# A change to a kernel

A Trainium2 kernel in Tile. Each change is traced through the code before it is run; then its result is given, and at the end why.

## The inputs

From the reference program:

~~~python
D_MODEL = 2048
BATCH = 1
SEQ = 256
DEPTH = 2
N_A_LAYERS = DEPTH // 2
N_B_LAYERS = DEPTH - N_A_LAYERS
CHUNK = 128
A_WIDTH = D_MODEL
A_GROUPS = 8
A_GROUP_DIM = A_WIDTH // A_GROUPS
HEAD_DIM = 64
N_Q_HEADS = D_MODEL // HEAD_DIM
N_KV_HEADS = 4
Q_PER_KV = N_Q_HEADS // N_KV_HEADS
WINDOW = 128
ROPE_THETA = 10000.0
D_FF = 4 * D_MODEL
LN_EPS = 1e-5
DEEPNORM_ALPHA = (2.0 * DEPTH) ** 0.25
DEEPNORM_BETA = (8.0 * DEPTH) ** -0.25
kernel_name = "yoco_sgu_swa_sink_deepnorm_trunk"
_drawn_inputs = setup_inputs
def setup_inputs(seed: int = 0) -> dict:
    key = jax.random.key(seed)
    ks = jax.random.split(key, 20)
    f32 = jnp.float32
    def nrm(k, shape, scale):
        return jax.random.normal(k, shape, f32) * scale
    x = jax.random.normal(ks[0], (BATCH, SEQ, D_MODEL), f32)
    a_w_in = nrm(ks[1], (N_A_LAYERS, D_MODEL, 2 * A_WIDTH), D_MODEL ** -0.5)
    a_b_in = nrm(ks[2], (N_A_LAYERS, 2 * A_WIDTH), 0.02)
    a_ln_v_g = 1.0 + nrm(ks[3], (N_A_LAYERS, A_WIDTH), 0.02)
    a_ln_v_b = nrm(ks[4], (N_A_LAYERS, A_WIDTH), 0.02)
    a_w_s = nrm(ks[5], (N_A_LAYERS, A_GROUPS, CHUNK, CHUNK), CHUNK ** -0.5)
    a_b_s = 1.0 + nrm(ks[6], (N_A_LAYERS, A_GROUPS, CHUNK), 0.1)
    a_w_out = nrm(ks[7], (N_A_LAYERS, A_WIDTH, D_MODEL), DEEPNORM_BETA * A_WIDTH ** -0.5)
    w_k = nrm(ks[8], (D_MODEL, N_KV_HEADS * HEAD_DIM), D_MODEL ** -0.5)
    w_v = nrm(ks[9], (D_MODEL, N_KV_HEADS * HEAD_DIM), DEEPNORM_BETA * D_MODEL ** -0.5)
    kv_w = jnp.concatenate([w_k, w_v], axis=-1)
    kv_b = nrm(ks[10], (2 * N_KV_HEADS * HEAD_DIM,), 0.02)
    b_w_q = nrm(ks[11], (N_B_LAYERS, D_MODEL, N_Q_HEADS * HEAD_DIM), D_MODEL ** -0.5)
    b_b_q = nrm(ks[12], (N_B_LAYERS, N_Q_HEADS * HEAD_DIM), 0.02)
    b_sinks = nrm(ks[13], (N_B_LAYERS, N_Q_HEADS), 1.0)
    b_w_o = nrm(ks[14], (N_B_LAYERS, N_Q_HEADS * HEAD_DIM, D_MODEL),
                DEEPNORM_BETA * (N_Q_HEADS * HEAD_DIM) ** -0.5)
    mlp_w_up = nrm(ks[15], (DEPTH, D_MODEL, D_FF), DEEPNORM_BETA * D_MODEL ** -0.5)
    mlp_w_down = nrm(ks[16], (DEPTH, D_FF, D_MODEL), DEEPNORM_BETA * D_FF ** -0.5)
    ln_g = 1.0 + nrm(ks[17], (DEPTH, 2, D_MODEL), 0.02)
    ln_b = nrm(ks[18], (DEPTH, 2, D_MODEL), 0.02)
    return {"x": x, "a_w_in": a_w_in, "a_b_in": a_b_in, "a_ln_v_g": a_ln_v_g,
            "a_ln_v_b": a_ln_v_b, "a_w_s": a_w_s, "a_b_s": a_b_s, "a_w_out": a_w_out,
            "kv_w": kv_w, "kv_b": kv_b, "b_w_q": b_w_q, "b_b_q": b_b_q,
            "b_sinks": b_sinks, "b_w_o": b_w_o, "mlp_w_up": mlp_w_up,
            "mlp_w_down": mlp_w_down, "ln_g": ln_g, "ln_b": ln_b}
def setup_inputs(seed=0):
    import zlib
    import numpy as np
    out = dict(_drawn_inputs(seed))
    spreads = {}
    factors = {'a_b_in': 8.0,
     'a_ln_v_g': 31.234,
     'a_ln_v_b': 31.882,
     'kv_b': 7.821,
     'b_b_q': 64.0,
     'b_sinks': 8.0,
     'a_b_s': 3.63,
     'b_w_q': 2.919}
    for name, (base, spread) in spreads.items():
        noise = np.random.default_rng([zlib.crc32(name.encode()), seed]).standard_normal(out[name].shape)
        drawn = base * np.exp(spread * noise) if base else spread * noise
        out[name] = __import__('jax').numpy.asarray(drawn.astype(out[name].dtype))
    for name, factor in factors.items():
        out[name] = (out[name] * factor).astype(out[name].dtype)
    return out
~~~

## The kernel

This version passes the check below.

~~~python
from contextlib import ExitStack
import numpy as np
import concourse.bass as bass
import concourse.tile as tile
from concourse import mybir
from concourse._compat import with_exitstack
from concourse.masks import make_identity
F32 = mybir.dt.float32
F32R = mybir.dt.float32r
AF = mybir.ActivationFunctionType
ALU = mybir.AluOpType
AX = mybir.AxisListType
P = 128
S = 256
NT = S // P
D = 2048
NK = D // P
DFF = 4 * D
NFC = DFF // D
HD = 64
NQH = D // HD
NKV = 4
QPK = NQH // NKV
NG = 8
ALPHA = 4.0 ** 0.25
EPS = 1e-5
NEG = -3.0e38
TILE = 1024
RAW_AHEAD = 3
SPLIT_AHEAD = 3
class Weights:
    def __init__(self, nc, pool, tiles):
        self.nc, self.pool, self.tiles = nc, pool, tiles
        self.raw, self.parts = {}, {}
        self.n_raw = self.n_split = self.n_used = 0
    def ahead(self, n_raw, n_split):
        nc = self.nc
        while self.n_split < min(n_split, len(self.tiles)):
            self._load(self.n_split + 1)
            raw = self.raw.pop(self.n_split)
            hi = self.pool.tile([P, TILE], F32R, tag="w_hi", bufs=SPLIT_AHEAD + 1, name="w_hi")
            lo = self.pool.tile([P, TILE], F32R, tag="w_lo", bufs=SPLIT_AHEAD + 1, name="w_lo")
            nc.scalar.copy(out=hi, in_=raw)
            nc.vector.tensor_tensor(out=lo, in0=raw, in1=hi.bitcast(F32), op=ALU.subtract)
            self.parts[self.n_split] = (hi, lo)
            self.n_split += 1
        self._load(n_raw)
    def _load(self, n):
        while self.n_raw < min(n, len(self.tiles)):
            raw = self.pool.tile([P, TILE], F32, tag="w_raw", bufs=RAW_AHEAD + 1, name="w_raw")
            self.nc.sync.dma_start(out=raw, in_=self.tiles[self.n_raw])
            self.raw[self.n_raw] = raw
            self.n_raw += 1
    def get(self):
        n = self.n_used
        self.n_used += 1
        self.ahead(n + 1 + RAW_AHEAD, n + 1 + SPLIT_AHEAD)
        return self.parts.pop(n)
@with_exitstack
def trunk(ctx: ExitStack, tc: tile.TileContext, t, out):
    nc = tc.nc
    const = ctx.enter_context(tc.tile_pool(name="const", bufs=1))
    wpool = ctx.enter_context(tc.tile_pool(name="wpool", bufs=1))
    big = ctx.enter_context(tc.tile_pool(name="big", bufs=1))
    bc = ctx.enter_context(tc.tile_pool(name="bc", bufs=2))
    work = ctx.enter_context(tc.tile_pool(name="work", bufs=2))
    small = ctx.enter_context(tc.tile_pool(name="small", bufs=2))
    psum = ctx.enter_context(tc.tile_pool(name="psum", bufs=2, space=bass.MemoryType.PSUM))
    def tiles_of(name):
        w = t[name]
        return [w[i] for i in range(w.shape[0])]
    weights = Weights(nc, wpool, [
        x for name in ("win_v", "win_u", "wout", "up0", "down0", "kv", "wq", "wo", "up1", "down1")
        for x in ([] if name.startswith("down") else
                  mlp_order(tiles_of(name), tiles_of("down" + name[2:])) if name.startswith("up") else
                  tiles_of(name))
    ])
    ident = const.tile([P, P], F32, name="ident")
    make_identity(nc, ident)
    half = const.tile([P, 1], F32, name="half")
    nc.gpsimd.memset(half, -0.5)
    def load_const(name, shape, eng=None):
        c = const.tile(shape, F32, name=f"c_{name}")
        (eng or nc.gpsimd).dma_start(out=c, in_=t[name])
        return c
    def load_wide(name):
        c = bc.tile([P, D], F32, tag="wide", name=f"b_{name}")
        nc.gpsimd.dma_start(out=c, in_=t[name].partition_broadcast(P))
        return c
    def split(dst_hi, dst_lo, src):
        nc.scalar.copy(out=dst_hi, in_=src)
        nc.vector.tensor_tensor(out=dst_lo, in0=src, in1=dst_hi.bitcast(F32), op=ALU.subtract)
    def rows_product(stat, fillers=None):
        ps = psum.tile([P, NT, 512], F32, tag="mm", name="ps_r")
        for i in range(NK // 2):
            hi, lo = weights.get()
            for j in range(2):
                k = 2 * i + j
                wh, wl = hi[:, j * 512:(j + 1) * 512], lo[:, j * 512:(j + 1) * 512]
                for tok in range(NT):
                    xh = stat[:, k, tok * P:(tok + 1) * P]
                    xl = stat[:, k, S + tok * P:S + (tok + 1) * P]
                    first, last = k == 0, k == NK - 1
                    nc.tensor.matmul(out=ps[:, tok, :], lhsT=xh, rhs=wh, start=first, stop=False)
                    nc.tensor.matmul(out=ps[:, tok, :], lhsT=xh, rhs=wl, start=False, stop=False)
                    nc.tensor.matmul(out=ps[:, tok, :], lhsT=xl, rhs=wh, start=False, stop=last)
            if fillers is not None:
                fillers(i)
        return ps
    def cols_product(stat, fillers=None):
        ps = psum.tile([P, 2, 2 * S], F32, tag="mm", name="ps_c")
        for i in range(NK // 4):
            hi, lo = weights.get()
            for j in range(4):
                k = 4 * i + j
                for b in range(2):
                    w = slice(j * 256 + b * P, j * 256 + (b + 1) * P)
                    first, last = k == 0, k == NK - 1
                    def high():
                        nc.tensor.matmul(out=ps[:, b, :], lhsT=hi[:, w], rhs=stat[:, k, :],
                                         start=first, stop=last)
                    def low():
                        nc.tensor.matmul(out=ps[:, b, 0:S], lhsT=lo[:, w], rhs=stat[:, k, 0:S],
                                         start=False, stop=False)
                    if last:
                        low()
                        high()
                    else:
                        high()
                        low()
            if fillers is not None:
                fillers(i)
        return ps
    def gather_halves(ps, bias=None):
        part = work.tile([P, 2, S], F32, tag="part", name="part")
        if bias is None:
            nc.scalar.copy(out=part, in_=ps[:, :, S:])
        else:
            for b in range(2):
                nc.scalar.activation(out=part[:, b, :], in_=ps[:, b, S:], func=AF.Identity,
                                     bias=bias[:, b:b + 1])
        full = work.tile([P, 2, S], F32, tag="full", name="full")
        nc.vector.tensor_tensor(out=full, in0=ps[:, :, 0:S], in1=part, op=ALU.add)
        return full
    def stats_tile():
        return small.tile([P, NT, 4, 6], F32, tag="stats", name="stats")
    def moments(stats, tok):
        mv = small.tile([P, 2], F32, tag="mv", bufs=4, name="mv")
        nc.vector.bn_aggr(out=mv, in_=stats[:, tok])
        ve = small.tile([P, 1], F32, tag="ve", bufs=4, name="ve")
        nc.vector.tensor_scalar(out=ve, in0=mv[:, 1:2], scalar1=EPS, scalar2=None, op0=ALU.add)
        rstd = small.tile([P, 1], F32, tag="rstd", bufs=4, name="rstd")
        nc.gpsimd.tensor_tensor(out=rstd, in0=ve, in1=half, op=ALU.pow)
        return mv[:, 0:1], rstd
    def norm_transposed(acc, stats, g, b, xT):
        ms = [moments(stats, tok) for tok in range(NT)]
        for q in range(4):
            pt = psum.tile([P, 4, S], F32, tag="aux", name="pt")
            for tok in range(NT):
                mu, rstd = ms[tok]
                a = acc[:, tok, q * 512:(q + 1) * 512]
                nc.vector.tensor_scalar(out=a, in0=a, scalar1=mu, scalar2=rstd,
                                        op0=ALU.subtract, op1=ALU.mult)
                for k in range(4):
                    nc.tensor.transpose(out=pt[:, k, tok * P:(tok + 1) * P],
                                        in_=a[:, k * P:(k + 1) * P], identity=ident)
            for h in range(2):
                f = work.tile([P, 2, S], F32, tag="full", name="f")
                for k in range(2):
                    kk = 4 * q + 2 * h + k
                    nc.vector.tensor_scalar(out=f[:, k, :], in0=pt[:, 2 * h + k, :],
                                            scalar1=g[:, kk:kk + 1], scalar2=b[:, kk:kk + 1],
                                            op0=ALU.mult, op1=ALU.add)
                kk = slice(4 * q + 2 * h, 4 * q + 2 * h + 2)
                split(xT[:, kk, 0:S], xT[:, kk, S:], f)
    def norm_rows(x, g, b):
        for q in range(4):
            s = slice(q * 512, (q + 1) * 512)
            wide = [P, NT, 512]
            nc.vector.tensor_tensor(out=x[:, :, s], in0=x[:, :, s],
                                    in1=g[:, s].unsqueeze(1).to_broadcast(wide), op=ALU.mult)
            nc.vector.tensor_tensor(out=x[:, :, s], in0=x[:, :, s],
                                    in1=b[:, s].unsqueeze(1).to_broadcast(wide), op=ALU.add)
    def residual(acc, ps, n, stats, scale):
        s = slice(n * 512, (n + 1) * 512)
        for tok in range(NT):
            nc.vector.scalar_tensor_tensor(out=acc[:, tok, s], in0=acc[:, tok, s], scalar=scale,
                                           in1=ps[:, tok, :], op0=ALU.mult, op1=ALU.add)
            if stats is not None:
                nc.vector.bn_stats(out=stats[:, tok, n, :], in_=acc[:, tok, s])
    def mlp(x, xT, g0, b0):
        stats = stats_tile()
        for fc in range(NFC):
            hT = big.tile([P, NK, 2 * S], F32R, tag="hT", name="hT")
            for c in range(NK // 2):
                ps = cols_product(xT)
                full = gather_halves(ps)
                nc.vector.scalar_tensor_tensor(out=full, in0=full, scalar=0.0, in1=full,
                                               op0=ALU.max, op1=ALU.mult)
                split(hT[:, 2 * c:2 * c + 2, 0:S], hT[:, 2 * c:2 * c + 2, S:], full)
                if fc == 0 and c == 1:
                    norm_rows(x, g0, b0)
            for n in range(4):
                ps = rows_product(hT)
                residual(x, ps, n, stats if fc == NFC - 1 else None, ALPHA if fc == 0 else 1.0)
        return stats
    x = big.tile([P, NT, D], F32, tag="xa", name="x")
    xT = big.tile([P, NK, 2 * S], F32R, tag="xT", name="xT")
    ln_c = load_const("ln_c", [P, 6, NK])
    with tc.tile_pool(name="gating", bufs=1) as gp:
        raw = gp.tile([P, NK, S], F32, tag="uT", name="raw")
        for q in range(8):
            s = slice(2 * q, 2 * q + 2)
            (nc.scalar if q % 2 else nc.gpsimd).dma_start(out=raw[:, s, :], in_=t["xT"][:, s, :])
            if q == 0:
                weights.ahead(2, 1)
            split(xT[:, s, 0:S], xT[:, s, S:], raw[:, s, :])
        bv = []
        for n in range(4):
            bv.append(gp.tile([P, 512], F32, tag="bv", bufs=2, name="bv"))
            nc.gpsimd.dma_start(out=bv[n], in_=t["b_in_v"][:, n * 512:(n + 1) * 512].partition_broadcast(P))
        lnv_g = load_wide("lnv_g")
        lnv_b = load_wide("lnv_b")
        bu = gp.tile([P, NK], F32, name="bu")
        nc.gpsimd.dma_start(out=bu, in_=t["b_in_u"])
        bs = gp.tile([P, NG * P], F32, name="bs")
        nc.gpsimd.dma_start(out=bs, in_=t["b_s"].partition_broadcast(P))
        wsT = gp.tile([P, NG, P], F32, name="wsT")
        nc.gpsimd.dma_start(out=wsT, in_=t["w_sT"])
        nc.gpsimd.affine_select(out=wsT, in_=wsT, compare_op=ALU.is_ge, fill=0.0, base=0,
                                pattern=[[0, NG], [1, P]], channel_multiplier=-1)
        nc.gpsimd.dma_start(out=x, in_=t["x"].rearrange("(b p) d -> p b d", p=P))
        v = gp.tile([P, NT, D], F32, name="v")
        vstats = stats_tile()
        for n in range(4):
            ps = rows_product(xT)
            s = slice(n * 512, (n + 1) * 512)
            for tok in range(NT):
                tmp = work.tile([P, 512], F32, tag="part", name="tmp")
                nc.vector.tensor_tensor(out=tmp, in0=ps[:, tok, :], in1=bv[n], op=ALU.add)
                nc.scalar.activation(out=v[:, tok, s], in_=tmp, func=AF.Gelu)
                nc.vector.bn_stats(out=vstats[:, tok, n, :], in_=v[:, tok, s])
        def norm_v():
            for tok in range(NT):
                mu, rstd = moments(vstats, tok)
                for q in range(4):
                    s = slice(q * 512, (q + 1) * 512)
                    nc.vector.scalar_tensor_tensor(out=v[:, tok, s], in0=v[:, tok, s], scalar=mu,
                                                   in1=lnv_g[:, s], op0=ALU.subtract, op1=ALU.mult)
                    nc.vector.scalar_tensor_tensor(out=v[:, tok, s], in0=v[:, tok, s], scalar=rstd,
                                                   in1=lnv_b[:, s], op0=ALU.mult, op1=ALU.add)
        uT = gp.tile([P, NK, S], F32, tag="uT", name="uT")
        yT = big.tile([P, NK, 2 * S], F32R, tag="hT", name="yT")
        def gate(g):
            ps = psum.tile([P, 2, NT, P], F32, tag="aux", name="ps_g")
            for b in range(2):
                for c in range(NT):
                    d = (2 * g + b) * P
                    nc.tensor.matmul(out=ps[:, b, c, :], lhsT=v[:, c, d:d + P], rhs=wsT[:, g, :],
                                     start=True, stop=True)
            sg = work.tile([P, 2 * NT, P], F32, tag="part", name="sg")
            nc.vector.tensor_tensor(
                out=sg, in0=ps.rearrange("p b c i -> p (b c) i"),
                in1=bs[:, g * P:(g + 1) * P].unsqueeze(1).to_broadcast([P, 2 * NT, P]), op=ALU.add)
            y = work.tile([P, 2, S], F32, tag="full", name="y")
            nc.vector.tensor_tensor(out=y, in0=sg.rearrange("p (b c) i -> p b (c i)", b=2),
                                    in1=uT[:, 2 * g:2 * g + 2, :], op=ALU.mult)
            split(yT[:, 2 * g:2 * g + 2, 0:S], yT[:, 2 * g:2 * g + 2, S:], y)
        for c in range(NK // 2):
            ps = cols_product(xT)
            full = gather_halves(ps)
            for b in range(2):
                kk = 2 * c + b
                nc.scalar.activation(out=uT[:, kk, :], in_=full[:, b, :], func=AF.Gelu,
                                     bias=bu[:, kk:kk + 1])
            if c == 0:
                norm_v()
            if c >= 2:
                gate(c - 2)
        gate(6)
        gate(7)
    stats = stats_tile()
    g0, b0 = load_wide("ln_g00"), load_wide("ln_b00")
    for n in range(4):
        residual(x, rows_product(yT), n, stats, ALPHA)
    xT = big.tile([P, NK, 2 * S], F32R, tag="xT", name="xT1")
    norm_transposed(x, stats, ln_c[:, 0], ln_c[:, 1], xT)
    stats = mlp(x, xT, g0, b0)
    g0, b0 = load_wide("ln_g01"), load_wide("ln_b01")
    xT = big.tile([P, NK, 2 * S], F32R, tag="xT", name="xT2")
    norm_transposed(x, stats, ln_c[:, 2], ln_c[:, 3], xT)
    with tc.tile_pool(name="attn", bufs=2) as attn:
        cos = attn.tile([P, S], F32, bufs=1, name="cos")
        nc.gpsimd.dma_start(out=cos, in_=t["cos"])
        sin = attn.tile([P, S], F32, bufs=1, name="sin")
        nc.gpsimd.dma_start(out=sin, in_=t["sin"])
        bk = attn.tile([P, 2], F32, bufs=1, name="bk")
        nc.gpsimd.dma_start(out=bk, in_=t["b_k"])
        bq = attn.tile([P, NK], F32, bufs=1, name="bq")
        nc.gpsimd.dma_start(out=bq, in_=t["b_q"])
        bvv = attn.tile([P, NKV * HD], F32, bufs=1, name="bvv")
        nc.gpsimd.dma_start(out=bvv, in_=t["b_v"].partition_broadcast(P))
        sink = attn.tile([P, NQH], F32, bufs=1, name="sink")
        nc.gpsimd.dma_start(out=sink, in_=t["sinks"].partition_broadcast(P))
        mask = attn.tile([P, 2 * P], F32, bufs=1, name="mask")
        nc.gpsimd.memset(mask, 0.0)
        nc.gpsimd.affine_select(out=mask, in_=mask, compare_op=ALU.is_gt, fill=NEG, base=0,
                                pattern=[[1, 2 * P]], channel_multiplier=-1)
        nc.gpsimd.affine_select(out=mask, in_=mask, compare_op=ALU.is_ge, fill=NEG, base=P,
                                pattern=[[-1, 2 * P]], channel_multiplier=1)
        def rope(ps, bias, out_, scale):
            full = gather_halves(ps, bias)
            swap = attn.tile([P, 2, S], F32, tag="swap", name="swap")
            for q in range(4):
                src, dst = slice((q ^ 1) * 32, (q ^ 1) * 32 + 32), slice(q * 32, q * 32 + 32)
                if q % 2:
                    nc.scalar.copy(out=swap[dst], in_=full[src])
                else:
                    nc.vector.tensor_copy(out=swap[dst], in_=full[src])
            both = [P, 2, S]
            for a, table in ((full, cos), (swap, sin)):
                nc.vector.scalar_tensor_tensor(out=a, in0=a, scalar=scale,
                                               in1=table.unsqueeze(1).to_broadcast(both),
                                               op0=ALU.mult, op1=ALU.mult)
            nc.vector.tensor_tensor(out=out_, in0=full, in1=swap, op=ALU.add)
        kr = attn.tile([P, 2, S], F32, bufs=1, name="kr")
        rope(cols_product(xT), bk, kr, 1.0)
        kT = attn.tile([P, NKV, S], F32, bufs=1, name="kT")
        for g in range(NKV):
            src = kr[(g % 2) * HD:(g % 2 + 1) * HD, g // 2, :]
            nc.vector.tensor_copy(out=kT[0:HD, g, :], in_=src)
            nc.scalar.copy(out=kT[HD:P, g, :], in_=src)
        ps = psum.tile([P, NT, 512], F32, tag="mm", name="ps_v")
        for i in range(NK // 4):
            hi, lo = weights.get()
            for j in range(4):
                k = 4 * i + j
                wh, wl = hi[:, j * 256:(j + 1) * 256], lo[:, j * 256:(j + 1) * 256]
                for tok in range(NT):
                    o = ps[:, tok, 0:256]
                    xh = xT[:, k, tok * P:(tok + 1) * P]
                    xl = xT[:, k, S + tok * P:S + (tok + 1) * P]
                    first, last = k == 0, k == NK - 1
                    nc.tensor.matmul(out=o, lhsT=xh, rhs=wh, start=first, stop=False)
                    nc.tensor.matmul(out=o, lhsT=xh, rhs=wl, start=False, stop=False)
                    nc.tensor.matmul(out=o, lhsT=xl, rhs=wh, start=False, stop=last)
        vv = attn.tile([P, NT, NKV * HD], F32, bufs=1, name="vv")
        nc.vector.tensor_tensor(out=vv, in0=ps[:, :, 0:256],
                                in1=bvv.unsqueeze(1).to_broadcast([P, NT, NKV * HD]), op=ALU.add)
        oT = big.tile([P, NK, 2 * S], F32R, tag="hT", name="oT")
        def attention(g, qT):
            units = [(0, 0, 8, 1), (1, 0, 4, 2), (1, 4, 4, 2)]
            st = {}
            def scores(u):
                n, h0, nh, nb = units[u]
                sc = psum.tile([P, 1024], F32, tag="aux", name="sc")
                w = nb * P
                for h in range(h0, h0 + nh):
                    r = slice((h % 2) * HD, (h % 2 + 1) * HD)
                    i = (h % 2) * (nh // 2) + (h - h0) // 2
                    nc.tensor.matmul(out=sc[:, i * w:(i + 1) * w],
                                     lhsT=qT[r, h // 2, n * P:(n + 1) * P], rhs=kT[r, g, 0:w],
                                     start=True, stop=True)
                p = attn.tile([P, nh, w], F32, tag="p", name="p")
                m = mask[:, 2 * P - w:].unsqueeze(1).to_broadcast([P, nh, w])
                nc.vector.tensor_tensor(out=p, in0=sc.rearrange("p (h k) -> p h k", h=nh), in1=m,
                                        op=ALU.add)
                sk = sink[:, g * QPK + h0:g * QPK + h0 + nh].rearrange("p (j r) -> p r j", r=2)
                top = small.tile([P, nh], F32, tag="top", bufs=3, name="top")
                nc.vector.reduce_max(out=top, in_=p, axis=AX.X)
                top2 = top.rearrange("p (r j) -> p r j", r=2)
                nc.vector.tensor_tensor(out=top2, in0=top2, in1=sk, op=ALU.max)
                es = small.tile([P, nh], F32, tag="es", bufs=3, name="es")
                nc.vector.tensor_tensor(out=es.rearrange("p (r j) -> p r j", r=2), in0=sk, in1=top2,
                                        op=ALU.subtract)
                nc.vector.tensor_scalar(out=top, in0=top, scalar1=-1.0, scalar2=None, op0=ALU.mult)
                den = small.tile([P, nh], F32, tag="den", bufs=3, name="den")
                for i in range(nh):
                    nc.scalar.activation(out=p[:, i, :], in_=p[:, i, :], func=AF.Exp,
                                         bias=top[:, i:i + 1], accum_out=den[:, i:i + 1])
                nc.scalar.activation(out=es, in_=es, func=AF.Exp)
                rinv = small.tile([P, nh], F32, tag="rinv", bufs=3, name="rinv")
                nc.vector.tensor_tensor(out=rinv, in0=den, in1=es, op=ALU.add)
                nc.vector.reciprocal(out=rinv, in_=rinv)
                st["p", u], st["rinv", u] = p, rinv
            def flip(u):
                n, h0, nh, nb = units[u]
                p = st["p", u]
                ps = psum.tile([P, 8, P], F32, tag="aux", name="ps_p")
                for i in range(nh):
                    for b in range(nb):
                        nc.tensor.transpose(out=ps[:, i * nb + b, :], in_=p[:, i, b * P:(b + 1) * P],
                                            identity=ident)
                pT = attn.tile([P, 8, P], F32, tag="pT", name="pT")
                nc.scalar.copy(out=pT[:, 0:4, :], in_=ps[:, 0:4, :])
                nc.vector.tensor_copy(out=pT[:, 4:8, :], in_=ps[:, 4:8, :])
                st["pT", u] = pT
            def values(u):
                n, h0, nh, nb = units[u]
                pT = st["pT", u]
                if h0 == 0:
                    st["o", n] = attn.tile([P, QPK, HD], F32, tag="o", name="o")
                ps = psum.tile([P, nh, HD], F32, tag="aux", name="ps_o")
                for h in range(nh):
                    i = (h % 2) * (nh // 2) + h // 2
                    for b in range(nb):
                        nc.tensor.matmul(out=ps[:, h, :], lhsT=pT[:, i * nb + b, :],
                                         rhs=vv[:, b, g * HD:(g + 1) * HD],
                                         start=b == 0, stop=b == nb - 1)
                r = st["rinv", u].rearrange("p (r j) -> p j r", r=2)
                nc.vector.tensor_tensor(
                    out=st["o", n][:, h0:h0 + nh, :].rearrange("p (j r) d -> p j r d", r=2),
                    in0=ps.rearrange("p (j r) d -> p j r d", r=2),
                    in1=r.unsqueeze(3).to_broadcast([P, nh // 2, 2, HD]), op=ALU.mult)
            def turn(n):
                ps = psum.tile([P, 4, P], F32, tag="aux", name="ps_t")
                o = st["o", n].rearrange("p h d -> p (h d)")
                for b in range(4):
                    nc.tensor.transpose(out=ps[:, b, :], in_=o[:, b * P:(b + 1) * P], identity=ident)
                s = slice(n * P, (n + 1) * P)
                split(oT[:, 4 * g:4 * g + 4, s], oT[:, 4 * g:4 * g + 4, S + n * P:S + (n + 1) * P], ps)
            return [lambda: scores(0), lambda: scores(1), lambda: flip(0), lambda: scores(2),
                    lambda: values(0), lambda: flip(1), lambda: turn(0), lambda: values(1),
                    lambda: flip(2), lambda: values(2), lambda: turn(1)]
        steps = []
        def do_step(_):
            for _ in range(2):
                if steps:
                    steps.pop(0)()
        for g in range(NKV):
            qT = attn.tile([P, 4, S], F32, tag="qT", name="qT")
            for c in range(2):
                ps = cols_product(xT, do_step)
                rope(ps, bq[:, 4 * g + 2 * c:4 * g + 2 * c + 2], qT[:, 2 * c:2 * c + 2, :], HD ** -0.5)
            while steps:
                steps.pop(0)()
            if g == 0:
                norm_rows(x, g0, b0)
            steps = attention(g, qT)
        stats = stats_tile()
        g0, b0 = load_wide("ln_g10"), load_wide("ln_b10")
        for n in range(4):
            residual(x, rows_product(oT, do_step if n == 0 else None), n, stats, ALPHA)
    xT = big.tile([P, NK, 2 * S], F32R, tag="xT", name="xT3")
    norm_transposed(x, stats, ln_c[:, 4], ln_c[:, 5], xT)
    stats = mlp(x, xT, g0, b0)
    g0, b0 = load_wide("ln_g11"), load_wide("ln_b11")
    for tok in range(NT):
        mu, rstd = moments(stats, tok)
        for q in range(4):
            s = slice(q * 512, (q + 1) * 512)
            a = x[:, tok, s]
            nc.vector.scalar_tensor_tensor(out=a, in0=a, scalar=mu, in1=g0[:, s],
                                           op0=ALU.subtract, op1=ALU.mult)
            nc.vector.scalar_tensor_tensor(out=a, in0=a, scalar=rstd, in1=b0[:, s],
                                           op0=ALU.mult, op1=ALU.add)
            nc.sync.dma_start(out=out[tok * P:(tok + 1) * P, s], in_=a)
def mlp_order(up, down):
    n_up, n_down = len(up) // NFC, len(down) // NFC
    order = []
    for fc in range(NFC):
        order += up[fc * n_up:(fc + 1) * n_up] + down[fc * n_down:(fc + 1) * n_down]
    return order
def row_tiles(w):
    k, n = w.shape
    return w.reshape(k // 256, 2, P, n // 512, 512).transpose(3, 0, 2, 1, 4).reshape(-1, P, TILE)
def col_tiles(w):
    k, n = w.shape
    return w.reshape(k // 512, 4, P, n // 256, 256).transpose(3, 0, 2, 1, 4).reshape(-1, P, TILE)
def by_partition(v):
    return v.reshape(-1, P).T
def tables():
    f32 = np.float32
    freq = f32(10000.0) ** (-np.arange(0, HD, 2, dtype=f32) / f32(HD))
    ang = np.arange(S, dtype=f32)[:, None] * freq[None, :]
    cos, sin = np.cos(ang).T, np.sin(ang).T
    return np.concatenate([cos] * 4).astype(f32), np.concatenate([-sin, sin] * 2).astype(f32)
def layout(i):
    a = {k: np.asarray(v) for k, v in i.items()}
    x = a["x"][0]
    d = {"x": x, "xT": x.reshape(S, NK, P).transpose(2, 1, 0)}
    d["win_v"], d["win_u"] = row_tiles(a["a_w_in"][0][:, D:]), col_tiles(a["a_w_in"][0][:, :D])
    d["wout"] = row_tiles(a["a_w_out"][0])
    kv, kb = a["kv_w"], NKV * HD
    d["kv"] = np.concatenate([col_tiles(kv[:, :kb]), col_tiles(kv[:, kb:])])
    d["wq"], d["wo"] = col_tiles(a["b_w_q"][0]), row_tiles(a["b_w_o"][0])
    for l in range(2):
        d[f"up{l}"] = col_tiles(a["mlp_w_up"][l])
        d[f"down{l}"] = np.concatenate(
            [row_tiles(a["mlp_w_down"][l][fc * D:(fc + 1) * D]) for fc in range(NFC)])
    d["b_in_v"], d["b_in_u"] = a["a_b_in"][:, D:], by_partition(a["a_b_in"][0, :D])
    d["lnv_g"], d["lnv_b"] = a["a_ln_v_g"], a["a_ln_v_b"]
    d["b_s"] = a["a_b_s"].reshape(1, NG * P)
    d["w_sT"] = a["a_w_s"][0].transpose(2, 0, 1)
    g, b = a["ln_g"], a["ln_b"]
    d["ln_c"] = np.stack([by_partition(v) for v in (g[0, 0], b[0, 0], g[0, 1], b[0, 1], g[1, 0], b[1, 0])], 1)
    for l in range(2):
        for s in range(2):
            d[f"ln_g{l}{s}"], d[f"ln_b{l}{s}"] = g[l, s][None], b[l, s][None]
    d["cos"], d["sin"] = tables()
    d["b_k"], d["b_v"] = by_partition(a["kv_b"][:kb]), a["kv_b"][None, kb:]
    d["b_q"] = by_partition(a["b_b_q"][0])
    d["sinks"] = a["b_sinks"]
    return {k: np.ascontiguousarray(v) for k, v in d.items()}
def kernel(**inputs):
    import concourse.bacc as bacc
    from concourse.bass_utils import run_bass_kernel_spmd
    arrays = layout(inputs)
    nc = bacc.Bacc("TRN2", target_bir_lowering=False, num_devices=1)
    t = {k: nc.dram_tensor(f"in_{k}", v.shape, mybir.dt.from_np(v.dtype), kind="ExternalInput").ap()
         for k, v in arrays.items()}
    out = nc.dram_tensor("out", (S, D), F32, kind="ExternalOutput").ap()
    with tile.TileContext(nc) as tc:
        trunk(tc, t, out)
    r = run_bass_kernel_spmd(nc, [{f"in_{k}": v for k, v in arrays.items()}], core_ids=[0])
    return r.results[0]["out"].reshape(1, S, D)
~~~

## The check

Each version is built for the chip and then run in the instruction-level simulator with its race detector on. The run must end, and the outputs must be finite and agree with the reference within bounds. A version can fail by a data race, a semaphore race, a deadlock, NaN or inf, wrong values, a read of memory that it has not written, or a refusal by the build. The simulator fills memory that was never written with NaN and refuses most reads of bytes that still belong to an earlier tile. Tile gives a tile its slot at its first write; tiles of one tag take their slots in the order in which the code first writes them, while other ready work may be reordered; a deadlock over slots is found when the kernel is built.

## Change 1, to the kernel above

~~~diff
--- before.py
+++ after.py
@@ -29,28 +29,38 @@
 RAW_AHEAD = 3
 SPLIT_AHEAD = 3
 class Weights:
-    def __init__(self, nc, pool, tiles):
-        self.nc, self.pool, self.tiles = nc, pool, tiles
+    def __init__(self, tc, pool, tiles):
+        self.tc, self.nc, self.pool, self.tiles = tc, tc.nc, pool, tiles
+        self.others = []
         self.raw, self.parts = {}, {}
         self.n_raw = self.n_split = self.n_used = 0
     def ahead(self, n_raw, n_split):
         nc = self.nc
         while self.n_split < min(n_split, len(self.tiles)):
-            self._load(self.n_split + 1)
+            self.load(self.n_split + 1)
             raw = self.raw.pop(self.n_split)
             hi = self.pool.tile([P, TILE], F32R, tag="w_hi", bufs=SPLIT_AHEAD + 1, name="w_hi")
             lo = self.pool.tile([P, TILE], F32R, tag="w_lo", bufs=SPLIT_AHEAD + 1, name="w_lo")
-            nc.scalar.copy(out=hi, in_=raw)
-            nc.vector.tensor_tensor(out=lo, in0=raw, in1=hi.bitcast(F32), op=ALU.subtract)
+            for s in self.pieces(self.n_split):
+                nc.scalar.copy(out=hi[:, s], in_=raw[:, s])
+                nc.vector.tensor_tensor(out=lo[:, s], in0=raw[:, s], in1=hi[:, s].bitcast(F32),
+                                        op=ALU.subtract)
             self.parts[self.n_split] = (hi, lo)
             self.n_split += 1
-        self._load(n_raw)
-    def _load(self, n):
+        self.load(n_raw)
+    def pieces(self, n):
+        return [slice(0, TILE // 2), slice(TILE // 2, TILE)] if n == 0 else [slice(0, TILE)]
+    def load(self, n):
         while self.n_raw < min(n, len(self.tiles)):
             raw = self.pool.tile([P, TILE], F32, tag="w_raw", bufs=RAW_AHEAD + 1, name="w_raw")
-            self.nc.sync.dma_start(out=raw, in_=self.tiles[self.n_raw])
+            for s in self.pieces(self.n_raw):
+                self.dma(raw[:, s], self.tiles[self.n_raw][:, s])
             self.raw[self.n_raw] = raw
             self.n_raw += 1
+            if self.others:
+                self.dma(*self.others.pop(0))
+    def dma(self, out, in_):
+        self.tc.keep_in_program_order(self.nc.sync.dma_start(out=out, in_=in_))
     def get(self):
         n = self.n_used
         self.n_used += 1
@@ -69,7 +79,7 @@
     def tiles_of(name):
         w = t[name]
         return [w[i] for i in range(w.shape[0])]
-    weights = Weights(nc, wpool, [
+    weights = Weights(tc, wpool, [
         x for name in ("win_v", "win_u", "wout", "up0", "down0", "kv", "wq", "wo", "up1", "down1")
         for x in ([] if name.startswith("down") else
                   mlp_order(tiles_of(name), tiles_of("down" + name[2:])) if name.startswith("up") else
@@ -79,6 +89,8 @@
     make_identity(nc, ident)
     half = const.tile([P, 1], F32, name="half")
     nc.gpsimd.memset(half, -0.5)
+    warm = const.tile([P, 1], F32, name="warm")
+    nc.scalar.activation(out=warm, in_=half, func=AF.Gelu)
     def load_const(name, shape, eng=None):
         c = const.tile(shape, F32, name=f"c_{name}")
         (eng or nc.gpsimd).dma_start(out=c, in_=t[name])
@@ -206,38 +218,46 @@
         return stats
     x = big.tile([P, NT, D], F32, tag="xa", name="x")
     xT = big.tile([P, NK, 2 * S], F32R, tag="xT", name="xT")
-    ln_c = load_const("ln_c", [P, 6, NK])
     with tc.tile_pool(name="gating", bufs=1) as gp:
         raw = gp.tile([P, NK, S], F32, tag="uT", name="raw")
         for q in range(8):
-            s = slice(2 * q, 2 * q + 2)
-            (nc.scalar if q % 2 else nc.gpsimd).dma_start(out=raw[:, s, :], in_=t["xT"][:, s, :])
-            if q == 0:
-                weights.ahead(2, 1)
-            split(xT[:, s, 0:S], xT[:, s, S:], raw[:, s, :])
-        bv = []
+            for k in ([slice(0, 1), slice(1, 2)] if q == 0 else [slice(2 * q, 2 * q + 2)]):
+                weights.dma(raw[:, k, :], t["xT"][:, k, :])
+                if k.start == 0:
+                    weights.load(1)
+                split(xT[:, k, 0:S], xT[:, k, S:], raw[:, k, :])
+            weights.ahead(q + 2, q + 1 if q < SPLIT_AHEAD else 0)
+        bv = gp.tile([P, D], F32, tag="v", name="bv")
         for n in range(4):
-            bv.append(gp.tile([P, 512], F32, tag="bv", bufs=2, name="bv"))
-            nc.gpsimd.dma_start(out=bv[n], in_=t["b_in_v"][:, n * 512:(n + 1) * 512].partition_broadcast(P))
-        lnv_g = load_wide("lnv_g")
-        lnv_b = load_wide("lnv_b")
+            s = slice(n * 512, (n + 1) * 512)
+            weights.others.append((bv[:, s], t["b_in_v"][:, s].partition_broadcast(P)))
+        bs = gp.tile([P, NG * P], F32, name="bs")
+        wsT = gp.tile([P, NG, P], F32, name="wsT")
+        lnv_g = bc.tile([P, D], F32, tag="wide", name="lnv_g")
+        lnv_b = bc.tile([P, D], F32, tag="wide", name="lnv_b")
         bu = gp.tile([P, NK], F32, name="bu")
-        nc.gpsimd.dma_start(out=bu, in_=t["b_in_u"])
-        bs = gp.tile([P, NG * P], F32, name="bs")
-        nc.gpsimd.dma_start(out=bs, in_=t["b_s"].partition_broadcast(P))
-        wsT = gp.tile([P, NG, P], F32, name="wsT")
-        nc.gpsimd.dma_start(out=wsT, in_=t["w_sT"])
-        nc.gpsimd.affine_select(out=wsT, in_=wsT, compare_op=ALU.is_ge, fill=0.0, base=0,
-                                pattern=[[0, NG], [1, P]], channel_multiplier=-1)
-        nc.gpsimd.dma_start(out=x, in_=t["x"].rearrange("(b p) d -> p b d", p=P))
+        ln_c = const.tile([P, 6, NK], F32, name="ln_c")
+        weights.others.append((wsT, t["w_sT"]))
+        for w, name in ((lnv_g, "lnv_g"), (lnv_b, "lnv_b")):
+            for s in (slice(0, D // 2), slice(D // 2, D)):
+                weights.others.append((w[:, s], t[name][:, s].partition_broadcast(P)))
+        weights.others.append((bu, t["b_in_u"]))
+        weights.others.append((bs, t["b_s"].partition_broadcast(P)))
+        for b in range(NT):
+            for s in (slice(0, D // 2), slice(D // 2, D)):
+                weights.others.append((x[:, b, s], t["x"][b * P:(b + 1) * P, s]))
+        weights.others.append((ln_c, t["ln_c"]))
         v = gp.tile([P, NT, D], F32, name="v")
         vstats = stats_tile()
         for n in range(4):
             ps = rows_product(xT)
+            if n == 0:
+                nc.gpsimd.affine_select(out=wsT, in_=wsT, compare_op=ALU.is_ge, fill=0.0, base=0,
+                                        pattern=[[0, NG], [1, P]], channel_multiplier=-1)
             s = slice(n * 512, (n + 1) * 512)
             for tok in range(NT):
                 tmp = work.tile([P, 512], F32, tag="part", name="tmp")
-                nc.vector.tensor_tensor(out=tmp, in0=ps[:, tok, :], in1=bv[n], op=ALU.add)
+                nc.vector.tensor_tensor(out=tmp, in0=ps[:, tok, :], in1=bv[:, s], op=ALU.add)
                 nc.scalar.activation(out=v[:, tok, s], in_=tmp, func=AF.Gelu)
                 nc.vector.bn_stats(out=vstats[:, tok, n, :], in_=v[:, tok, s])
         def norm_v():
~~~

### Trace

1. Hunks in order.
 - `Weights`: takes `tc`, gains `others`, `pieces`, `load`, `dma`. Tile 0's load and split are cut into halves, and each raw load pops one entry from `others`. It touches tags `w_raw`, `w_hi`, `w_lo` (4 slots each) and the sync queue.
 - The constructor call passes `tc`.
 - `warm`: a [P,1] Gelu of `half`.
 - Gating prologue: the `xT` loads move to the sync queue, with `weights.ahead(q + 2, q + 1 if q < SPLIT_AHEAD else 0)`. `bv` becomes one [P,2048] tile with `tag="v"`. The loads of `bv`, `wsT`, `lnv_g`, `lnv_b`, `bu`, `bs`, `x`, `ln_c` are queued in `others`.
 - First product loop: `affine_select` on `wsT` moves after the `n == 0` product, and the bias add reads `bv[:, s]`.

2. `warm`. `half` is written by `nc.gpsimd.memset(half, -0.5)` before the activation reads it. Input and output are [P,1] fp32 in SBUF and nothing reads `warm`. This closes.

3. Pieces. For n = 0 the slices are 0:512 and 512:1024, which cover TILE = 1024. `hi[:, s]` is written before `hi[:, s].bitcast(F32)` is read, piece by piece. For other n one slice covers the tile. This closes.

4. Prologue counts.
 - q=0: `load(1)` loads raw 0, and `ahead(2,1)` splits 0 and loads raw 1.
 - q=1: `ahead(3,2)` splits 1 and loads raw 2.
 - q=2: `ahead(4,3)` splits 2 and loads raw 3.
 - q=3 to q=7: `ahead(5,0)` to `ahead(9,0)` split nothing and load raw 4, 5, 6, 7, 8.
 So n_raw = 9, n_split = 3, and `others` is still empty throughout.

5. Does loading nine raws into four slots deadlock? Raw 7 reuses raw 3's slot, so it waits for split 3, which the code emits only at the first `get`. Behind raw 7, in kept order on sync, is the `xT` load of q=7. Split 3 needs only raw 3 and the fourth `w_hi`/`w_lo` slot, both available without `xT` q=7. It may be scheduled ahead of the q=7 split, because the two share no tile and no tag. Raw 8 waits for split 4, whose hi slot is part 0's. Part 0 is freed by the k=0,1 matmuls, which need `xT` k=0,1 only. No cycle is shown here. How `tc.keep_in_program_order` acts beyond holding this order is not in the printed lines.

6. When do the `others` entries get emitted? `get` number m calls `ahead(m + 4, m + 4)`, and a pop happens only when n_raw grows past 9.
 - m = 0 to 5 ask for at most 9, so they load nothing.
 - m = 6 loads raw 9 and pops `bv` 0:512.
 - m = 7 loads raw 10 and pops `bv` 512:1024.
 - m = 8 and 9 pop the other two `bv` quarters.
 - m = 10 pops `wsT`; 11 to 14 pop `lnv_g` and `lnv_b` halves; 15 `bu`; 16 `bs`; 17 to 20 `x`; 21 `ln_c`.
 `rows_product` uses NK // 2 = 8 gets, so n=0 covers m = 0..7 and n=1 covers m = 8..15.

7. Is each moved read after its write? `bv[:, 0:512]` is read after n=0, emitted at m=6. Quarters 1, 2, 3 are emitted at m=7, 8, 9, before the reads after n=1, 2, 3. `lnv_g`/`lnv_b` are read in `norm_v`, after m=31. `bu`, `bs`, `x`, `ln_c` also arrive by m=21, ahead of their uses. The remaining one is `wsT`: `nc.gpsimd.affine_select(out=wsT, in_=wsT, ...` is emitted after the n=0 product, that is after m=7, while the `wsT` load is popped at m=10. Nothing writes `wsT` before that read. The mask is therefore applied to unwritten bytes, and the later DMA, ordered after it as a write after write, puts unmasked weights over the result. This is a certain fault when the kernel runs: a read of memory never written.

8. Tag `v`. `bv = gp.tile([P, D], F32, tag="v", name="bv")` and `v = gp.tile([P, NT, D], F32, name="v")` sit in pool `gating`, `bufs=1`. `v` has no explicit tag. The default tag is the tile's name, and both variable name and `name` are "v", so the two share one slot of 16 KiB. Does the lifetime of `bv` end before `v` is first written?
 - First write of `v`: n=0, tok=0, `nc.scalar.activation(out=v[:, tok, s], in_=tmp, func=AF.Gelu)`.
 - Last read of `bv`: n=3, tok=1, `in1=bv[:, s]` with s = 1536:2048.
 So the first Gelu must wait for the release of `bv`, which depends on all eight adds.

9. Can the eight adds run without any Gelu? Each add writes a `tmp` of tag `part` in `work`, which has `bufs=2`. Add n=0 tok=0 takes slot 0 and n=0 tok=1 takes slot 1. Add n=1 tok=0 needs one of them back, which requires a Gelu that reads one of the first two `tmp`. Either Gelu waits for the slot of `v`, which waits for `bv`, whose release waits for adds 3 to 8. The cycle is: Gelu 1 or 2 → release of `bv` → add 3 → release of `tmp` 1 or 2 → Gelu 1 or 2.

10. Could reordering break it? The third `tmp` cannot come before one of the first two is released, since tag `part` has only two slots. No other first write of tag `v` exists, and no other reader could release `tmp`. A wider pool or an earlier last read of `bv` would be needed, and neither is printed. In the earlier code `bv` had its own tag `bv`, so Gelu 1 waited only on its `tmp`. The cycle holds on every schedule and is a slot deadlock, found when the kernel is built.

11. Other checks.
 - `lnv_g` and `lnv_b` now use tag `wide` with two slots, like the `load_wide` calls they replace. First writes occur at m=11 and m=13, and `g0`, `b0` follow after `norm_v`, so the order is sound.
 - The sync DMAs with `partition_broadcast` have DRAM sources and fp32 on both sides, so there is no cast. The Trainium skill's DMA page allows a repeated source and asks for GpSimd only for a cast or an accumulate.
 - Space: gating loses the old `bv` (4 KiB) and gains nothing of note, since the new `bv` lies inside the slot of `v`.
 - `x` and `ln_c` keep their own tiles, and `load_const` is merely unused.

12. Weighing. Two faults are certain from the printed lines: the slot cycle through `bv`, `v` and `tmp`, and the `affine_select` of `wsT` three gets before its load. The cycle is met at scheduling, while the kernel is built. The unwritten read shows in the simulator, unless the builder itself objects to it while tracing, which the printed lines do not tell. The forecast is a deadlock over the single slot of tag `v`, with the read of unwritten `wsT` as the second possibility.

Verdict before the run: it deadlocks (chance of passing: 3 in 100).

### Result

The version deadlocked.

~~~text
DeadlockException: Deadlock detected!
Tile v_158 (needed by I-298, InstActivation from kernel.py::261) is waiting for a slot of tag 'v' (without tag= or offset=, a tile's tag is its name) of pool 'gating' (bufs=1); all of that tag's slots are held by bv_151.
Tile b_ln_g00_1657 (needed by I-1658, InstDMACopy from kernel.py::100) is waiting for a slot of tag 'wide' of pool 'bc' (bufs=2); all of that tag's slots are held by lnv_b_155, lnv_g_154.
Tile tmp_457 (needed by I-458, InstTensorTensor from kernel.py::260) is waiting for a slot of tag 'part' of pool 'work' (bufs=2); all of that tag's slots are held by tmp_296, tmp_300.
Tile ps_r_624 (needed by I-631, InstMatmult from kernel.py::116) is waiting for a slot of tag 'mm' of pool 'psum' (bufs=2); all of that tag's slots are held by ps_r_304, ps_r_465.
Tile w_hi_645 (needed by I-647, InstTensorCopy from kernel.py::45) is waiting for a slot of tag 'w_hi' (without tag= or offset=, a tile's tag is its name) of pool 'wpool' (bufs=4); all of that tag's slots are held by w_hi_564, w_hi_582, w_hi_600, w_hi_627.
Tile w_raw_715 (needed by I-716, InstDMACopy from kernel.py::63) is waiting for a slot of tag 'w_raw' (without tag= or offset=, a tile's tag is its name) of pool 'wpool' (bufs=4); all of that tag's slots are held by w_raw_643, w_raw_661, w_raw_679, w_raw_697.
If the tiles on a line above must be live at the same time, raise bufs= for their tag or give some of them another tag.
  line 533, in kernel: with tile.TileContext(nc) as tc:
~~~

## Trying a fix

Steps 8 to 10 hold: bv_151 keeps the one slot v_158 needs at I-298, while tmp_296 and tmp_300 block tmp_457. A repair must part bv from v; tag hT adds no space. Step 7's wsT read needs the mask after n == 1.

~~~diff
--- before.py
+++ after.py
@@ -228,5 +228,5 @@
                 split(xT[:, k, 0:S], xT[:, k, S:], raw[:, k, :])
             weights.ahead(q + 2, q + 1 if q < SPLIT_AHEAD else 0)
-        bv = gp.tile([P, D], F32, tag="v", name="bv")
+        bv = big.tile([P, D], F32, tag="hT", name="bv")
         for n in range(4):
             s = slice(n * 512, (n + 1) * 512)
@@ -252,5 +252,5 @@
         for n in range(4):
             ps = rows_product(xT)
-            if n == 0:
+            if n == 1:
                 nc.gpsimd.affine_select(out=wsT, in_=wsT, compare_op=ALU.is_ge, fill=0.0, base=0,
                                         pattern=[[0, NG], [1, P]], channel_multiplier=-1)
~~~

The first Gelu finds the slot of v free, so each tmp is released. The next owner of hT is yT, first written in gate(0) after all eight bias adds, and no add needs yT. The slot is already 32 KiB, so bv adds nothing. The wsT load at get 10 now precedes the mask, emitted after get 15. The remaining risk is a fault hidden behind the deadlock, such as the kept order of sync loads; none is visible. Chance of passing: 89 in 100.

The patched version passed the check.

The run confirms both edits together; neither was run alone, and the patched version was not run on a chip. The patch cures the slot cycle and puts the mask behind the load of `wsT`. It gives up the mask's place after the first product, now one product later, and `yT` must wait for the last bias add, which the code already puts before `gate(0)`. The try is too strict in "A repair must part bv from v" as far as the cycle goes: eight slots of tag `part` would also break the cycle, since all eight adds could then run before the first Gelu, though at 2 KiB each they would not fit in SBUF once pool `attn` is open. No such version was run.

## Why change 1 failed

The deciding rule is that a tile without `tag=` or `offset=` takes its name as tag, and at `bufs=1` the later tile of a tag waits for the last use of the earlier one. It comes from the message and from the pool lines. Here that last use could not come, because the third bias add needed a `part` slot that only a waiting Gelu could free. Before the change `bv` had a tag of its own, so a Gelu never waited for a later bias add.

The second rule is that an instruction reads what the code wrote before it: a mask in place must be emitted after its load. Before the change the `wsT` load stood on the line before `affine_select`.

On a chip. The build stops while the instructions are being ordered, so no program exists and nothing reaches a chip.

The trace in hindsight. The forecast was right, and steps 8 and 9 decided it.

Step 10 is false in "A wider pool or an earlier last read of `bv` would be needed": another tag is enough, as the patched version shows. The try's "Steps 8 to 10 hold" is therefore too wide by that sentence.

Step 11 is false in saying that the DMA page asks for GpSimd "only for a cast or an accumulate": the page also sends indirect DMAs there. None of the moved loads is indirect, so the step's conclusion stands.

Recounted, these hold: nine raws and three splits after the prologue, the first pop at m=6, `wsT` at m=10.

Step 7's second fault stands in the code, but no run showed it, since the build stopped first. The patched version lacks it: `if n == 1:` places the `affine_select` after m=15.

Step 5 left the unseen behaviour of `keep_in_program_order` open; the patched version keeps that prologue and passes.

To carry over. When a change makes a tile share the slots of a tag with a later tile, check, whatever `bufs` is, that the last use of the tile whose slot the later one needs can happen before the later one's first write, counting the slots of every temporary between them. When a load moves into a queue popped by a loop, count the pop at which it is emitted against its first reader.
